# A change to a kernel

A Trainium2 kernel in raw Bass. Each change is traced through the code before it is run; then its result is given, and at the end why.

## The inputs

From the reference program:

~~~python
D_MODEL = 1024
BATCH = 1
SEQ = 256
DEPTH = 1
D_MIX = D_MODEL
HEAD_DIM = 64
SB_HEADS = 8
SB_WIDTH = SB_HEADS * HEAD_DIM
SG_HEADS = 8
SG_WIDTH = SG_HEADS * HEAD_DIM
D_IN = 3 * SB_WIDTH + 2 * SG_WIDTH
CHUNK = 128
Q_BLOCK = 128
N_GROUPS = 4
EXPERTS_PER_GROUP = 8
TOP_K = 2
D_EXPERT = 512
EPS = 1e-6
DA_HEADS = 4
DA_DIM = 64
NSA_HEADS = 8
NSA_GROUPS = 2
NSA_DIM = 64
NSA_CMP_BLOCK = 32
NSA_SEL_BLOCK = 64
NSA_TOPN = 16
NSA_WINDOW = 512
NSA_CMP_HIDDEN = 256
MEM_LEN = 256
CA_HEADS = 4
CA_DIM = 128
PEER_HEADS = 8
PEER_NKEYS = 128
PEER_EXPERTS = PEER_NKEYS * PEER_NKEYS
PEER_DKEY = 256
PEER_TOPK = 16
PEER_CHUNK = 128
DA_QK = DA_HEADS * 2 * DA_DIM
DA_V = DA_HEADS * 2 * DA_DIM
NSA_Q = NSA_HEADS * NSA_DIM
NSA_KV = 6 * NSA_GROUPS * NSA_DIM
NSA_G = NSA_HEADS * 3
IN_SIZES = (DA_QK, DA_QK, DA_V, NSA_Q, NSA_KV, NSA_G, D_MODEL, D_MODEL)
IN_TOTAL = DA_QK * 2 + DA_V + NSA_Q + NSA_KV + NSA_G + 2 * D_MODEL
_drawn_inputs = setup_inputs
def setup_inputs(seed=0):
    out = dict(first_inputs(seed))
    for name, value in second_inputs(seed + 1).items():
        if name != "x":
            out[name + "_2"] = value
    return out
def setup_inputs(seed=0):
    import zlib
    import numpy as np
    out = dict(_drawn_inputs(seed))
    spreads = {}
    factors = {'sg_norm_g': 4.612,
     'b_spatial': 3.265,
     'sb_out_norm_g': 3.105,
     'sg_out_norm_g': 3.976,
     'ffn_norm_g': 2.678,
     'b_router_group': 4.22,
     'b_router_expert': 4.327,
     'norm_mix_2': 4.17,
     'diff_subln_2': 5.756,
     'nsa_cmp_pos_2': 3.514,
     'nsa_ck_w1_2': 2.689,
     'nsa_ck_w2_2': 2.679,
     'norm_cross_2': 8.0,
     'norm_mem_2': 8.0,
     'norm_ffn_2': 45.961,
     'norm_final_2': 8.027}
    for name, (base, spread) in spreads.items():
        noise = np.random.default_rng([zlib.crc32(name.encode()), seed]).standard_normal(out[name].shape)
        drawn = base * np.exp(spread * noise) if base else spread * noise
        out[name] = __import__('jax').numpy.asarray(drawn.astype(out[name].dtype))
    for name, factor in factors.items():
        out[name] = (out[name] * factor).astype(out[name].dtype)
    return out
~~~

## The kernel

This version passes the check below. Parts that the changes do not touch are left out, as marked.

~~~python
from contextlib import ExitStack
import concourse.bass as bass
from concourse import mybir
F32 = mybir.dt.float32
F32R = mybir.dt.float32r
U32 = mybir.dt.uint32
ALU = mybir.AluOpType
ACT = mybir.ActivationFunctionType
AX = mybir.AxisListType.X
EPS = 1e-6
SLOTS = 64
D = 1024
# ... lines 13 to 18 left out
class Steps:
    def __init__(self, sem, names):
        self.sem, self.names, self.count = sem, list(names), 0
        self.value = {n: i + 1 for i, n in enumerate(self.names)}
        assert len(self.value) == len(self.names)
    def up(self, name):
        assert self.names[self.count] == name, (self.names[self.count], name)
        self.count += 1
        return self.sem, 1
    def at(self, name):
        return self.sem, self.value[name]
    def end(self):
        return self.sem, len(self.names)
class Own:
    def __init__(self, sem):
        self.sem, self.count = sem, 0
    def up(self):
        self.count += 1
        return self.sem, 1
    def at(self):
        return self.sem, self.count
class Bump:
    def __init__(self, t, lo, hi):
        self.t, self.at, self.hi = t, lo, hi
# ... lines 43 to 49 left out
def program(nc, x, const, small, rows, w_in, w_sp, w_out, w_r, w_gate, w_up, w_down, mem, w_in2, ck1, ck2,
            w_a, w_b, w_out2, w_cq, w_ckv, w_co, w_pq, subk, uv, gp, fin2, out):
    with ExitStack() as ctx:
# ... lines 53 to 59 left out
        def sem(name):
            return ctx.enter_context(nc.semaphore(name))
        AR = sb("AR", [128, 8 * 4096])
# ... lines 63 to 70 left out
        ST = sb("ST", [128, 64])
# ... lines 72 to 94 left out
        def P(b, n=1):
            return PSt[:, b * 512:(b + n) * 512]
# ... lines 97 to 111 left out
        ring = [sem(f"ring{i}") for i in range(10)]
# ... lines 113 to 144 left out
        def high_quarters(act, name, steps, quarters=range(4), landed=None):
            act.wait_ge(*(landed or arrived(name)))
            w, hi = raw(name), HI[loads[name][2]][:, :]
            for k in quarters:
                cs = slice(1024 * k, 1024 * k + 1024)
                act.activation(hi[:, cs], w[:, cs], ACT.Copy).then_inc(*steps.up(f"{name}.{k}"))
        def low_quarters(eng, name, highs, steps, quarters=range(4)):
            w, hi, lo = raw(name), HI[loads[name][2]][:, :], LO[loads[name][1]][:, :]
            for k in quarters:
                cs = slice(1024 * k, 1024 * k + 1024)
                eng.wait_ge(*highs.at(f"{name}.{k}"))
                eng.tensor_tensor(lo[:, cs], w[:, cs], hi[:, cs].bitcast(F32), ALU.subtract).then_inc(*steps.up(f"{name}.{k}"))
        def mm(pe, o, l, r, start, stop):
            return pe.matmul(o, l, r, start=start, stop=stop, skip_group_check=True)
        wm_set = sem("wm_set")
# ... lines 160 to 170 left out
        def turned(pe, name, X, o, m, lows=None, xlows=None, tag=None):
            wh, wl = halves_of(name)
            ms = slice(m * 128, m * 128 + 128)
# ... lines 174 to 180 left out
        def turned_pair(pe, name, X, lows, xlows, tag, steps, bank):
            wh, wl = halves_of(name)
            for c in range(8):
# ... lines 184 to 186 left out
                for m in range(2):
                    ms = slice(m * 128, m * 128 + 128)
# ... lines 189 to 197 left out
        def tokens(pe, name, X, o, tt, lows=None, xlows=None, tag=None, ncol=512):
# ... lines 199 to 207 left out
        def matvec(pe, o, lhs, rhs, n):
            for c in range(n):
                t = mm(pe, o, lhs(c), rhs(c), c == 0, c == n - 1)
            return t
# ... lines 212 to 220 left out
        def turn_act(act, X, gain, steps, tag, turned, name, cs=range(8)):
# ... lines 222 to 226 left out
        def turn_dve(dve, X, gain, highs, steps, tag, cs=range(8)):
            for c in cs:
                if c % 2 == 0:
                    dve.wait_ge(*highs.at(f"{tag}{c + 1}"))
                dve.scalar_tensor_tensor(X[1][:, c, :], chunk(c), 1.0 if gain is None else gain[:, c:c + 1],
                                         X[0][:, c, :].bitcast(F32), ALU.mult, ALU.subtract).then_inc(*steps.up(f"{tag}{c}"))
# ... lines 233 to 240 left out
        rms = Steps(sem("rms"), ["half", "x", "vg", "mixg", "mixb", "ffn", "end1", "o", "mem", "c0", "s0", "c1", "s1", "end2a", "end2b"])
# ... lines 242 to 246 left out
        own, a_own = Own(sem("dve_own")), Own(sem("act_own"))
# ... lines 248 to 250 left out
        ld_in0 = sem("ld_in0")
        ld_x, ld_id, ld_sm, ld_co, ld_rw, ld_wr, ld_ws = (sem(f"ld_{n}") for n in ("x", "id", "sm", "co", "rw", "wr", "ws"))
        gated, broken = [f"m{c}" for c in range(4, 8)], fours("m")
        a_pe = Steps(sem("a_pe"), [*split_steps("turn"), *fours("q"), *fours("k"), "z0", "z1", "z2", *twos("g"), *twos("u"),
                                   "sum0", "sum1", "sum2", "space", *twos("v"), "turn2.2", "turn2.3", "pv", "turn2.0", "turn2.1",
                                   "r00", "r01", "r10", "r11"])
        a_act = Steps(sem("a_act"), ["sq", "xs0", "in0.0", *eights("x"), "in0.1", "in0.2", "in0.3", *split_steps("in1"), *fours("q"),
# ... lines 258 to 260 left out
        a_dve = Steps(sem("a_dve"), ["ss", "mean", "xs1", "in0.0", *eights("x"), "in0.1", "in0.2", "in0.3", *split_steps("in1"),
# ... lines 262 to 264 left out
                                     *split_steps("out1"), "meanb", "msb", *broken, "r00", "r01", "r10", "r11"])
        a_pool = Steps(sem("a_pool"), ["ws"])
        wk = Bump(Wk, 0, 9200)
        w2 = Bump(AR, 6 * 4096, 8 * 4096)
# ... lines 269 to 277 left out
        def mixers_sp(sp):
# ... lines 279 to 293 left out
            for name, step in (("eu0", "k3"), ("out0", "g1"), ("out1", "u1"), ("ed0", "v1"), ("eu2", "turn2.1"), ("eg1", "r01"),
                               ("ed1", "r01"), ("eu1", "r11"), ("eg2", "r11")):
                sp.wait_ge(*a_pe.at(step))
                load_piece(sp, name, 2 if name in ("out0", "out1") else len(load_order))
        def mixers_pe(pe):
# ... lines 299 to 315 left out
            for b, (kt, qt) in enumerate(blocks):
                for h in range(8):
                    r = slice(64 * (h % 2), 64 * (h % 2) + 64)
# ... lines 319 to 355 left out
            for h in range(8):
                i = h % 2 * 4 + h // 2
                cs = slice(h * 64, h * 64 + 64)
                mm(pe, P(0)[:, cs], A[:, 0, i, :], AV[:, 0, cs], True, True)
                mm(pe, P(1)[:, cs], A[:, 1, i, :], AV[:, 0, cs], True, False)
                t = mm(pe, P(1)[:, cs], A[:, 2, i, :], AV[:, 1, cs], False, True)
# ... lines 362 to 443 left out
        def mixers_dve(dve):
            zeros = AR[:, 6 * 4096:6 * 4096 + 128]
# ... lines 446 to 543 left out
        m_dve_names += ["r00", "r01", "r10", "r11", "g0", "g1", "mean1", "mean2"]
        m_pe, m_act, m_dve = Steps(sem("m_pe"), m_pe_names), Steps(sem("m_act"), m_act_names), Steps(sem("m_dve"), m_dve_names)
        f_pe, f_act, f_dve = sem("f_pe"), sem("f_act"), sem("f_dve")
        f_ld = [sem(f"f_ld{i}") for i in range(3)]
        wk = Bump(Wk, 0, 4800)
        w2 = Bump(AR, 6 * 4096, 8 * 4096)
        XGH = rounded("XGH", "AR", 6 * 4096 + 6144, 2048)
        halves = tuple(v[:, :].rearrange("p (t d) -> p t d", t=2) for v in (XGH, XHt))
        NE = [RW[:, 256 * c if c < 2 else 1024 + 256 * c:][:, 0:256] for c in range(4)]
        SQ = [AR[:, at:at + 512] for at in range(7 * 4096 + 2048, 8 * 4096, 512)]
# ... lines 554 to 579 left out
        YL = rounded("YL", "AR", w2.at, 1024)[:, :].rearrange("p (b n) -> p b n", b=2)
# ... lines 581 to 604 left out
        def turned_rows(j, tt, k):
            bank = tt if j == 0 or k >= 2 else 2 + tt
            at = 128 * (k % 2 if j else k)
            return P(bank)[:, at:at + 128]
# ... lines 609 to 612 left out
        def logits_pe(pe, tt, cs):
            for c in cs:
# ... lines 615 to 622 left out
        def experts_pe(pe):
# ... lines 624 to 628 left out
            pe.wait_ge(*a_dve.at("r11"))
# ... lines 630 to 654 left out
            def add(ex):
# ... lines 656 to 659 left out
                for tt in range(2):
                    for j in range(2):
                        r = slice(64 * j, 64 * j + 64)
# ... lines 663 to 728 left out
        def experts_act(act):
# ... lines 730 to 733 left out
            def rows(j, tt, name, step, ks):
                act.wait_ge(*m_pe.at(f"{step}{tt}"))
                for k in ks:
# ... lines 737 to 849 left out
        def experts_dve(dve):
# ... lines 851 to 854 left out
            def lows(tt):
                dve.wait_ge(*m_act.at(f"xh{tt}"))
                by_chunk = lambda v: v.rearrange("p (c n) -> p c n", c=8)
                dve.scalar_tensor_tensor(by_chunk(halves[1][:, tt, :]), H[:, tt, :].rearrange("p (n c) -> p c n", c=8), ST[:, tt:tt + 1],
                                         by_chunk(halves[0][:, tt, :].bitcast(F32)), ALU.mult, ALU.subtract).then_inc(*m_dve.up(f"xl{tt}"))
# ... lines 860 to 883 left out
            dve.tensor_scalar(crf, rkf, float(SLOTS), None, ALU.is_ge).then_inc(*m_dve.up("rest0"))
# ... lines 885 to 892 left out
            for ex in range(32):
# ... lines 894 to 905 left out
                dve.scalar_tensor_tensor(YL[:, b, :], P(6), SLOT_GATE[:, b:b + 1], YH[:, b, :].bitcast(F32), ALU.mult,
                                         ALU.subtract).then_inc(*m_dve.up(f"ys{ex}"))
# ... lines 908 to 915 left out
        rest_at = Bump(AR, 6 * 4096, 8 * 4096)
# ... lines 917 to 919 left out
        rest_places = [AR[:, 2 * 4096:3 * 4096], AR[:, 3 * 4096:4 * 4096], Wk[:, 4800:8896]]
# ... lines 921 to 937 left out
        def rest_pe(pe):
            pe.wait_ge(*m_dve.at("r11"))
            g, u, d = (v.rearrange("p (c n) -> p c n", c=c) for v, c in zip(rest_places, (8, 8, 4)))
            for ex in range(32):
                for tt in range(2):
# ... lines 943 to 947 left out
                    matvec(pe, P(4 + 2 * tt), x8, lambda c: g[:, c, :], 8).then_inc(f_pe, 1)
                    pe.wait_ge(f_ld[1], 16 * (ex + 1))
                    matvec(pe, P(5 + 2 * tt), x8, lambda c: u[:, c, :], 8).then_inc(f_pe, 1)
# ... lines 951 to 973 left out
        def rest_dve(dve):
            with overflowed(dve):
# ... lines 976 to 982 left out
                dve.wait_ge(*m_dve.at("r11"))
# ... lines 984 to 988 left out
        GAINED = AR[:, 6 * 4096:6 * 4096 + 2048].rearrange("p (t d) -> p t d", t=2)
# ... lines 990 to 1080 left out
        b_pe, b_act, b_dve = Steps(sem("b_pe"), b_pe_names), Steps(sem("b_act"), b_act_names), Steps(sem("b_dve"), b_dve_names)
        b_pool = Steps(sem("b_pool"), ["h0", "h1", "kp"])
        ld_c2 = sem("ld_c2")
        wk = Bump(Wk, 0, 9200)
        w2 = Bump(AR, 6 * 4096, 8 * 4096)
# ... lines 1086 to 1107 left out
        SGA = w2(2048, "p (t n) -> p t n", t=2)
# ... lines 1109 to 1111 left out
        tiles = ((0, slice(0, 128)), (1, slice(128, 384)))
        MM = RW[:, :].rearrange("p (t d) -> p t d", t=2)
        MX2 = tuple(rounded(n, "AR", at, 2048)[:, :].rearrange("p (c t) -> p c t", c=8)
                    for n, at in (("MH", 6 * 4096), ("ML", 6 * 4096 + 2048)))
        junk = AR[:, 6 * 4096 + 1024:6 * 4096 + 3072].rearrange("p (t d) -> p t d", t=2)
        ld_mem, ld_bd = sem("ld_mem"), sem("ld_bd")
        def mixers2_sp(sp):
# ... lines 1119 to 1125 left out
            for name, step in (("b4", b_pe.at("q3")), ("b5", b_pe.at("k3")),
# ... lines 1127 to 1129 left out
                               ("cq", b_pe.at("mk3")), ("co", b_pe.at("mk3")), ("o20", b_pe.at("mv1")), ("pq0", b_pe.at("mv1"))):
# ... lines 1131 to 1134 left out
        def score_of(n):
            if n < 8:
                return slice(64 * (n % 2), 64 * (n % 2) + 64), bq, bk, n // 2, n // 2, float(2.0 ** (-2.0 * (n // 2 + 1)))
            j, h = (n - 8) // 8, head_of(n)
            return slice(64 * (h // 4), 64 * (h // 4) + 64), qB, kV, h % 4, 2 + j, float(2.0 ** -(h + 1.0))
# ... lines 1140 to 1147 left out
        def mixers2_pe(pe):
            def row_turned(tt, c):
                return tr(pe, chunk(c)[:, tt * 128:tt * 128 + 128], H[:, tt, c::8])
            pe.wait_ge(*m_dve.at("r01"))
            for c in range(4):
                row_turned(0, c)
            pe.wait_ge(*m_dve.at("r11"))
# ... lines 1155 to 1174 left out
            for name, tag, bank, before in (("b3", "qb", 0, "q"), ("b4", "kv", 2, "k")):
                for m in range(4):
# ... lines 1177 to 1179 left out
                    turned(pe, name, X2, P(bank + m % 2)[:, 0:256], m, *((b_dve,) if m == 0 else ())).then_inc(*b_pe.up(f"{tag}{m}"))
# ... lines 1181 to 1183 left out
            def piece_pe(i):
                if i in (1, 2):
# ... lines 1186 to 1191 left out
                    for l in range(16 * i - 16, 16 * i):
                        q = slice(32 * (l % 4), 32 * (l % 4) + 32)
                        for b in range(2):
                            r = slice(64 * b, 64 * b + 64)
# ... lines 1196 to 1203 left out
                elif i == 5:
                    pe.wait_ge(*b_act.at("hid"))
                    pe.wait_ge(ld_c2, 16)
                    for g in range(2):
                        r = slice(64 * g, 64 * g + 64)
# ... lines 1209 to 1216 left out
                elif i == 9:
                    pe.wait_ge(*b_dve.at("bd"))
                    for tt in range(2):
                        for h in range(8):
                            r = slice(64 * (h // 4), 64 * (h // 4) + 64)
# ... lines 1222 to 1233 left out
            def values(n):
                p = PT[:, n % 4, :]
                pe.wait_ge(*b_act.at(f"pt{n}"))
                if n < 8:
                    cs = slice(n // 2 * 128, n // 2 * 128 + 128)
                    mm(pe, P(4)[:, cs], p[:, 0:128], VA[:, 0, cs], True, True)
                    mm(pe, P(5)[:, cs], p[:, 128:256], VA[:, 0, cs], True, False)
                    t = mm(pe, P(5)[:, cs], p[:, 256:384], VA[:, 1, cs], False, True)
                    t.then_inc(*b_pe.up(f"val{n}"))
                else:
# ... lines 1244 to 1246 left out
                    vs = [slice(128 * j + 64 * g, 128 * j + 64 * g + 64) for g in range(2)]
# ... lines 1248 to 1257 left out
            def unit_pe(n):
                kind, k, (c0, c1) = unit_part(n)
                xs = slice(k % 2 * 128, k % 2 * 128 + 128) if kind else None
# ... lines 1261 to 1328 left out
        def mixers2_act(act):
# ... lines 1330 to 1375 left out
            def gate_out(k):
                j, tt = k // 2, k % 2
                act.wait_ge(*b_pe.at(f"g{j}{tt}"))
                act.activation((SGA, SGB)[j // 2][:, tt, (j % 2) * 512:(j % 2) * 512 + 512], P(3), ACT.Copy, scale=ST[:, 2 + tt:3 + tt]).then_inc(*b_act.up(f"g{j}{tt}"))
            for n in range(27):
                for i in (n, n + 1) if n < 24 and n % 2 == 0 else ():
                    for tt, cs in tiles:
                        act.wait_ge(*b_dve.at(f"mx{i}.{tt}"))
                        t = act.activation(S4[:, i % 4, cs], S4[:, i % 4, cs], ACT.Exp, bias=bmx[:, i, tt:tt + 1],
# ... lines 1385 to 1432 left out
        def mixers2_dve(dve):
            dve.wait_ge(*m_dve.at("r11"))
# ... lines 1435 to 1450 left out
            def evac(dst, tag, banks, ms, scale=1.0):
                for m in ms:
# ... lines 1453 to 1468 left out
            dve.tensor_scalar(lm[:, 4:5], lm[:, 3:4], lm[:, 2:3], -0.2, ALU.subtract, ALU.add).then_inc(*own.up())
# ... lines 1470 to 1483 left out
            def piece_dve(i):
# ... lines 1485 to 1491 left out
                elif i == 10:
                    dve.wait_ge(*b_pe.at("score"))
                    for g in range(2):
                        dve.tensor_tensor(SC[:, :, 4 * g:4 * g + 4, :].rearrange("p t h c -> p t (h c)"),
                                          P(6 + g)[:, 0:64].rearrange("p (t a) -> p t a", t=2),
                                          co["cmpb"].rearrange("p (t a) -> p t a", t=2)[:, :, 32 * g:32 * g + 32], ALU.add).then_inc(
                            *b_dve.up(f"cs{g}"))
# ... lines 1499 to 1501 left out
                    dve.tensor_tensor(scf, scf, bc(csf[0].unsqueeze(2), [128, 16, 8]), ALU.subtract).then_inc(*b_dve.up("csub"))
# ... lines 1503 to 1518 left out
            def weights(n):
                if n < 8:
# ... lines 1521 to 1525 left out
                    for tt, cs in tiles:
                        t = scaled(dve, S4[:, (n + 1) % 4, cs], S4[:, (n + 1) % 4, cs], den[:, n + 1, tt:tt + 1])
                    t.then_inc(*own.up())
                    dve.wait_ge(*own.at())
                    for tt, cs in tiles:
                        t = dve.scalar_tensor_tensor(S4[:, n % 4, cs], S4[:, n % 4, cs], den[:, n, tt:tt + 1], S4[:, (n + 1) % 4, cs],
                                                     ALU.mult, ALU.add)
                    t.then_inc(*b_dve.up(f"w{n}"))
                else:
# ... lines 1535 to 1541 left out
                    for tt, cs in tiles:
                        t = scaled(dve, S4[:, n % 4, cs], S4[:, n % 4, cs], den[:, n, tt:tt + 1])
                    t.then_inc(*b_dve.up(f"w{n}"))
            for n in range(27):
                for m in to_weigh(n - 2) if n % 2 == 0 else ():
                    weights(m)
                for i in (n, n + 1) if n < 24 and n % 2 == 0 else ():
# ... lines 1549 to 1558 left out
                    for tt, cs in tiles:
                        dve.tensor_reduce(bmx[:, i, tt:tt + 1], s[:, cs], AX, ALU.max, negate=True).then_inc(*b_dve.up(f"mx{i}.{tt}"))
# ... lines 1561 to 1586 left out
                elif n in (16, 17):
                    for c in range(4 * n - 64, 4 * n - 60):
                        if c % 2 == 0:
                            dve.wait_ge(*b_act.at(f"y{c + 1}"))
                        dve.scalar_tensor_tensor(MX2[1][:, c, :], memory_chunk(c), sm["g_mem"][:, c:c + 1], MX2[0][:, c, :].bitcast(F32),
                                                 ALU.mult, ALU.subtract).then_inc(*b_dve.up(f"y{c}"))
                if low_step(n) in HIGHS:
                    low_quarters(dve, HIGHS[low_step(n)][0], b_act, b_dve, HIGHS[low_step(n)][1])
        def mixers2_pool(pool):
            rstd_pool(pool, m_dve.at("mean2"), "end1", 0, 4)
            pool.wait_ge(*rms.at("end1"))
            pool.wait_ge(*b_dve.at("b1.3"))
            for tt in range(2):
                pool.tensor_scalar(H[:, tt, :], GAINED[:, tt, :], ST[:, tt:tt + 1], None, ALU.mult).then_inc(*b_pool.up(f"h{tt}"))
            pool.wait_ge(*b_dve.at("kv3.e"))
            pool.wait_ge(*b_pool.at("h1"))
            pool.memset(KP[:, 16:32, :], 0.0).then_inc(*b_pool.up("kp"))
# ... lines 1604 to 1616 stand in the diff
                     26: "s30", 29: "qp01", 30: "s01", 33: "qp11", 34: "s11", 37: "qp21", 38: "s21", 41: "qp31", 42: "s31"}
        CHAIN_DVE = {7: "meanc1", 11: "neg1", 13: "soft1", 21: "w1", 25: "means1"}
        k_pe, k_act = Steps(sem("k_pe"), CHAIN_PE.values()), Steps(sem("k_act"), CHAIN_ACT.values())
        k_dve = Steps(sem("k_dve"), CHAIN_DVE.values())
        p_act = Steps(sem("p_act"), ["exp01", *(f"exp{n}" for n in range(1, 8))])
        p_dve_names = ["best00", "idx00", "sub00", "gates00", "idx01", "sub01", "gates01"]
        for n in range(1, 8):
            p_dve_names += [f"idx{n}", *(["apart7"] if n == 7 else []), f"sub{n}", f"gates{n}"]
        p_dve = Steps(sem("p_dve"), p_dve_names)
        ld_sk, ld_gp, ld_fin, st_out = sem("ld_sk"), sem("ld_gp"), sem("ld_fin"), sem("st_out")
        ckT = Wk[:, 1024:2048].rearrange("p (m t) -> p m t", m=4)
        CV = Wk[:, 3072:4096].rearrange("p (t n) -> p t n", t=2)
        XT = [Wk[:, at:at + 1024].rearrange("p (c t) -> p c t", c=8) for at in (4096, 5120)]
# ... lines 1630 to 1634 left out
        S = AR[:, 6 * 4096:7 * 4096].rearrange("p (a n) -> p a n", a=32)
        at7 = 7 * 4096
        JUNK = [AR[:, at7:at7 + 1024], AR[:, at7 + 1024:at7 + 2048]]
        CPT = [v.rearrange("p (m h n) -> p m h n", m=2, h=4) for v in JUNK]
        OT = AR[:, at7:at7 + 512].rearrange("p (h t) -> p h t", h=4)
        GC = AR[:, at7 + 512:at7 + 1024].rearrange("p (n j) -> p n j", j=16)
        CS4 = [AR[:, at7 + 2048 + 1024 * t:at7 + 3072 + 1024 * t].rearrange("p (h n) -> p h n", h=4) for t in range(2)]
        GA, GB = (AR[:, at7 + 2048 + 512 * k:at7 + 2560 + 512 * k].rearrange("p (n j) -> p n j", j=16) for k in range(2))
        FO = AR[:, 6 * 4096:6 * 4096 + 2048].rearrange("p (t d) -> p t d", t=2)
        JUNKE = AR[:, at7 + 3072:at7 + 4096]
        b0 = Bump(CO, 128, 1488)
        b1 = Bump(RW, 0, 2048)
        TS = b0(512, "p (a k) -> p a k", a=32)
        TF = b0(512, "p (a k) -> p a k", a=32)
        TIi = b0(64, "p (a k) -> p a k", a=4).bitcast(U32)
        IDX = b0(256).bitcast(U32)
        IDU, IDV = (b0(8).bitcast(U32) for _ in range(2))
# ... lines 1652 to 1664 left out
        tsv, tfv = (v.rearrange("p (t h c) k -> p t h c k", t=2, c=2) for v in (TS, TF))
        spans = ((0, 1), (1, 2), (2, 3), (3, 4), (4, 5), (5, 8), (8, 16))
        csc = float(128 ** -0.5)
        SGS = (SGA, SGB)
        def turn_half_pe(pe, src, banks, o):
            for c in range(8):
                t = tr(pe, P(banks[c // 4])[:, (c % 4) * 128:(c % 4) * 128 + 128], src[:, c::8])
            t.then_inc(*o)
        def turned_chunk(banks, c):
            return P(banks[c // 4])[:, (c % 4) * 128:(c % 4) * 128 + 128]
# ... lines 1675 to 1684 stand in the diff
                t = mm(pe, P(bank)[:, m * 128:m * 128 + 128], QP[:, m, :], SKS[:, 4 * ui + m, :], True, True)
            return t
        def scores_pe(pe, banks):
            for h in range(4):
                t = mm(pe, P(banks[h // 2])[:, (h % 2) * 256:(h % 2) * 256 + 256], cqT[:, h, :], ckT[:, h, :], True, True)
# ... lines 1690 to 1695 left out
        def memory_pe(pe, tt, bank):
            for h in range(4):
                o = P(bank)[:, h * 128:h * 128 + 128]
# ... lines 1699 to 1701 left out
        def cross_out_pe(pe, j, bank):
            w = raw("co").rearrange("p (c n) -> p c n", c=4)
            return matvec(pe, P(bank), lambda c: OT[:, c, :], lambda c: w[:, c, j * 512:j * 512 + 512], 4)
        def branch_pe(pe, v, tt, j, bank, cs=range(4)):
            o, w = ((OAT, "wa"), (OBT, "wb"))["ab".index(v)]
            ws = raw(w).rearrange("p (c n) -> p c n", c=4)
            for c in cs:
                t = mm(pe, P(bank), o[:, c, tt * 128:tt * 128 + 128], ws[:, c, j * 512:j * 512 + 512], c == 0, c == 3)
            return t
        def chunks_evac(act, tt, banks, gain, cs):
            for c in cs:
                t = act.activation(XT[tt][:, c, :], turned_chunk(banks, c), ACT.Copy, scale=1.0 if gain is None else gain[:, c:c + 1])
            return t
        def chunks_evac_dve(dve, tt, banks, gain, cs):
            for c in cs:
                t = dve.tensor_copy(XT[tt][:, c, :], turned_chunk(banks, c)) if gain is None else scaled(
                    dve, XT[tt][:, c, :], turned_chunk(banks, c), gain[:, c:c + 1])
# ... lines 1719 to 1733 left out
        def keys_evac(act, ui, tt, bank, ms):
            m0, m1 = ms[0], ms[-1] + 1
            return act.activation(S[:, tt * 16 + 4 * ui + m0:tt * 16 + 4 * ui + m1, :],
                                  P(bank)[:, m0 * 128:m1 * 128].rearrange("p (m n) -> p m n", n=128), ACT.Copy, scale=ST[:, 42 + tt:43 + tt])
        def queries_evac(act, bank, ms):
            m0, m1 = ms[0], ms[-1] + 1
            return act.activation(QP[:, m0:m1, :], P(bank)[:, m0 * 128:m1 * 128].rearrange("p (m t) -> p m t", t=128), ACT.Copy)
        def added(dve, tt, j, bank):
            h = H[:, tt, 512 * j:512 * j + 512]
            return dve.tensor_tensor(h, P(bank), h, ALU.add)
# ... lines 1744 to 1750 left out
        def halves_pe(pe):
# ... lines 1752 to 1760 left out
            pe.wait_ge(*l_dve.at("sb00"))
            branch_pe(pe, "b", 1, 0, 6, range(2))
            pe.wait_ge(*l_dve.at("sx01"))
            turn_half_pe(pe, SGA[:, 0, :], (2, 3), l_pe.up("tx0"))
            branch_pe(pe, "b", 1, 0, 6, range(2, 4)).then_inc(*l_pe.up("b10"))
            pe.wait_ge(*l_act.at("x0"))
            pe.wait_ge(*l_dve.at("x0"))
# ... lines 1768 to 1772 left out
            pe.wait_ge(*l_dve.at("h01"))
            turn_half_pe(pe, H[:, 0, :], (2, 3), l_pe.up("tz0"))
            branch_pe(pe, "a", 1, 0, 0, range(1, 2))
            pe.wait_ge(*l_act.at("z0"))
            pe.wait_ge(*l_dve.at("z0"))
            pe.wait_ge(*arrived("cq"))
            heads_pe(pe, "cq", 0, 4, range(4)).then_inc(*l_pe.up("cq0"))
            pe.wait_ge(*l_act.at("cqt0"))
# ... lines 1781 to 1783 left out
            pe.wait_ge(*l_dve.at("soft0"))
            maps_turned_pe(pe, 0, (4, 5)).then_inc(*l_pe.up("pt0"))
            branch_pe(pe, "a", 1, 1, 1, range(1))
            pe.wait_ge(*l_act.at("cpt0"))
            memory_pe(pe, 0, 2).then_inc(*l_pe.up("pv0"))
            branch_pe(pe, "a", 1, 1, 1, range(1, 2))
            pe.wait_ge(*l_act.at("ot0"))
            pe.wait_ge(*arrived("co"))
            cross_out_pe(pe, 0, 3).then_inc(*l_pe.up("w00"))
            cross_out_pe(pe, 1, 4).then_inc(*l_pe.up("w10"))
            branch_pe(pe, "a", 1, 1, 1, range(2, 3))
            pe.wait_ge(*l_dve.at("w10"))
            turn_half_pe(pe, H[:, 0, :], (5, 2), l_pe.up("tp0"))
            branch_pe(pe, "a", 1, 1, 1, range(3, 4)).then_inc(*l_pe.up("a11"))
            pe.wait_ge(*l_act.at("p0"))
# ... lines 1799 to 1816 stand in the diff
                act.activation(g[:, tt, :], g[:, tt, :], ACT.Sigmoid).then_inc(*l_act.up(f"sig{tt}{v}"))
        def halves_act(act):
            sigmoids(act, 1)
            act.wait_ge(*l_pe.at("tx0"))
            chunks_evac(act, 0, (2, 3), None, range(4)).then_inc(*l_act.up("x0"))
            act.wait_ge(*l_pe.at("tz0"))
            chunks_evac(act, 0, (2, 3), sm["g_cross"], range(4)).then_inc(*l_act.up("z0"))
            square_sum(act, H[:, 0, :], JUNK[0], ST[:, 40:41]).then_inc(*l_act.up("sqc0"))
            act.wait_ge(*l_pe.at("cq0"))
            act.activation(cqT, P(4).rearrange("p (m t) -> p m t", m=4), ACT.Copy).then_inc(*l_act.up("cqt0"))
            act.wait_ge(*l_dve.at("neg0"))
            softmax_act(act, 0, (2, 3)).then_inc(*l_act.up("soft0"))
            act.wait_ge(*l_pe.at("pt0"))
            for m in range(2):
                t = act.activation(CPT[0][:, m], P(4 + m).rearrange("p (h t) -> p h t", h=4), ACT.Copy)
            t.then_inc(*l_act.up("cpt0"))
            act.wait_ge(*l_pe.at("pv0"))
            act.activation(OT, P(2).rearrange("p (h t) -> p h t", h=4), ACT.Copy).then_inc(*l_act.up("ot0"))
            act.wait_ge(*l_pe.at("tp0"))
            chunks_evac(act, 0, (5, 2), sm["g_peer"], range(4)).then_inc(*l_act.up("p0"))
# ... lines 1837 to 1853 stand in the diff
                cs = slice(j * 512, j * 512 + 512)
                dve.wait_ge(*l_act.at(f"sig{tt}1"))
                for v in range(2):
                    g, c = SGS[v], "ab"[v]
                    dve.wait_ge(*l_pe.at(f"{c}{tt}{j}"))
                    dve.tensor_tensor(g[:, tt, cs], g[:, tt, cs], P(banks[v]), ALU.mult).then_inc(*l_dve.up(f"s{c}{tt}{j}"))
                dve.wait_ge(*l_dve.at(f"sb{tt}{j}"))
                dve.tensor_tensor(SGA[:, tt, cs], SGA[:, tt, cs], SGB[:, tt, cs], ALU.add).then_inc(*l_dve.up(f"sx{tt}{j}"))
# ... lines 1862 to 1864 left out
            chunks_evac_dve(dve, 0, (2, 3), None, range(4, 8)).then_inc(*l_dve.up("x0"))
            dve.wait_ge(*b_pool.at("h1"))
            for j in range(2):
                dve.wait_ge(*l_pe.at(f"r{j}0"))
                added(dve, 0, j, 4 + j).then_inc(*l_dve.up(f"h0{j}"))
            dve.wait_ge(*l_pe.at("tz0"))
            chunks_evac_dve(dve, 0, (2, 3), sm["g_cross"], range(4, 8)).then_inc(*l_dve.up("z0"))
            dve.wait_ge(*l_act.at("sqc0"))
            mean(dve, ST[:, 40:41], D).then_inc(*l_dve.up("meanc0"))
            dve.wait_ge(*l_pe.at("sc0"))
            softmax_max_dve(dve, 0, (2, 3)).then_inc(*l_dve.up("max0"))
            dve.wait_ge(*rms.at("c0"))
            dve.wait_ge(*l_dve.at("max0"))
            softmax_neg_dve(dve, 0).then_inc(*l_dve.up("neg0"))
            dve.wait_ge(*l_act.at("soft0"))
            dve.reciprocal(cden, cden).then_inc(*l_dve.up("den0"))
            dve.wait_ge(*l_dve.at("den0"))
            softmax_scale_dve(dve, 0).then_inc(*l_dve.up("soft0"))
            branch(1, 0, (0, 6))
            for j in range(2):
                dve.wait_ge(*l_pe.at(f"w{j}0"))
                added(dve, 0, j, 3 + j).then_inc(*l_dve.up(f"w{j}0"))
            dve.wait_ge(*l_pe.at("tp0"))
            chunks_evac_dve(dve, 0, (5, 2), sm["g_peer"], range(4, 8)).then_inc(*l_dve.up("p0"))
            dve.wait_ge(*l_act.at("sqs0"))
            mean(dve, ST[:, 42:43], D).then_inc(*l_dve.up("means0"))
            branch(1, 1, (1, 7))
            dve.tensor_tensor(ID64, ident[:, 0:64], ident[:, 64:128], ALU.add).then_inc(*l_dve.up("id64"))
        def halves_pool(pool):
            rstd_pool(pool, l_dve.at("meanc0"), "c0", 40, 41)
            rstd_pool(pool, l_dve.at("means0"), "s0", 42, 43)
        dotted, diags, summed = sem("dotted"), sem("diags"), sem("summed")
# ... lines 1897 to 1905 stand in the diff
                assert len(RING) == LENT_PLACE
                free = [len(RING)] + free
                RING.append(LENT)
            if g == LENT_UNTIL:
                free.remove(LENT_PLACE)
            if g in GROWS:
                slot, step = GROWS[g]
# ... lines 1913 to 1917 left out
        g_in = [sem(f"g_in{k}") for k in range(17)]
# ... lines 1919 to 1928 left out
        g_second = [sem(f"g_second{k}") for k in range(17)]
# ... lines 1930 to 1939 left out
        def peer_sp(sp):
            sp.wait_ge(*k_pe.at("cq1b"))
            load_piece(sp, "pq3")
            sp.wait_ge(*k_pe.at("q30b"))
# ... lines 1944 to 1954 left out
        def by_quarters(pe, tt, diag, rows, start, stop):
            for r in range(2):
                ps = slice(64 * r, 64 * r + 64)
# ... lines 1958 to 1975 left out
        def chain_pe(pe, name):
            if name == "tz1":
                pe.wait_ge(*l_dve.at("h11"))
                turn_half_pe(pe, H[:, 1, :], (1, 2), k_pe.up("tz1"))
            elif name in ("cq1a", "cq1b"):
                pe.wait_ge(*k_act.at("z1"))
                heads_pe(pe, "cq", 1, 0, TWO[name[-1]]).then_inc(*k_pe.up(name))
            elif name == "sc1":
                pe.wait_ge(*k_act.at("cqt1"))
                scores_pe(pe, (1, 2)).then_inc(*k_pe.up("sc1"))
            elif name == "pt1":
                pe.wait_ge(*k_dve.at("soft1"))
                maps_turned_pe(pe, 1, (1, 2)).then_inc(*k_pe.up("pt1"))
            elif name == "pv1":
                pe.wait_ge(*k_act.at("cpt1"))
                memory_pe(pe, 1, 1).then_inc(*k_pe.up("pv1"))
            elif name in ("w1a", "w1b"):
                j = "ab".index(name[-1])
                pe.wait_ge(*k_act.at("ot1"))
                cross_out_pe(pe, j, 1 + j).then_inc(*k_pe.up(name))
            elif name == "tp1":
                pe.wait_ge(*k_dve.at("w1"))
                turn_half_pe(pe, H[:, 1, :], (1, 2), k_pe.up("tp1"))
            elif name[0] == "q":
                ui, tt = unit_of(name[:3])
# ... lines 2001 to 2007 stand in the diff
                    pe.wait_ge(*k_act.at({"q30": "qp20", "q01": "qp30"}.get(name[:3], f"qp{ui - 1}1")))
                pe.wait_ge(*arrived(f"pq{ui}"))
                heads_pe(pe, f"pq{ui}", tt, 0, TWO[name[-1]]).then_inc(*k_pe.up(name))
            else:
                ui, tt = unit_of(name)
                pe.wait_ge(*k_act.at(f"qp{ui}{tt}"))
                if name != "key10":
                    pe.wait_ge(*k_act.at({"key20": "s10", "key30": "s20", "key01": "s30"}.get(name, f"s{ui - 1}1")))
# ... lines 2016 to 2021 stand in the diff
                    chain_pe(pe, CHAIN_PE[b])
                if b == TOTAL_AT + 1:
                    total_pe(pe, 0)
                if len(SIZES) - 8 <= b < len(SIZES) - 3:
                    spare(pe, 7, 8)
            total_pe(pe, 1)
        lent_summed = 1 + max(g for g in range(256) if place_of[g] == LENT_PLACE)
# ... lines 2029 to 2051 left out
        def chain_act(act, name):
            if name == "z1":
                act.wait_ge(*k_pe.at("tz1"))
                chunks_evac(act, 1, (1, 2), sm["g_cross"], range(8))
                square_sum(act, H[:, 1, :], JUNK[1], ST[:, 41:42]).then_inc(*k_act.up("z1"))
            elif name == "cqt1":
                act.wait_ge(*k_pe.at("cq1b"))
# ... lines 2059 to 2062 left out
            elif name == "cpt1":
                act.wait_ge(*k_pe.at("pt1"))
# ... lines 2065 to 2067 left out
            elif name == "ot1":
                act.wait_ge(*k_pe.at("pv1"))
                act.activation(OT, P(1).rearrange("p (h t) -> p h t", h=4), ACT.Copy).then_inc(*k_act.up("ot1"))
            elif name == "p1":
                act.wait_ge(*k_pe.at("tp1"))
                chunks_evac(act, 1, (1, 2), sm["g_peer"], range(8))
                square_sum(act, H[:, 1, :], JUNK[1], ST[:, 43:44]).then_inc(*k_act.up("p1"))
            elif name[0] == "q":
                ui, tt = unit_of(name)
                act.wait_ge(*k_pe.at(f"q{ui}{tt}b"))
                queries_evac(act, 0, range(4)).then_inc(*k_act.up(name))
            else:
                ui, tt = unit_of(name)
                act.wait_ge(*k_pe.at(f"key{ui}{tt}"))
# ... lines 2082 to 2084 left out
                keys_evac(act, ui, tt, 3, range(4)).then_inc(*k_act.up(name))
# ... lines 2086 to 2090 left out
        def peer_act(act):
            act.wait_ge(*l_dve.at("id64"))
# ... lines 2093 to 2125 left out
        batches = Own(dotted)
# ... lines 2127 to 2141 left out
        def chain_dve(dve, name):
# ... lines 2143 to 2145 left out
            elif name == "neg1":
                dve.wait_ge(*k_pe.at("sc1"))
# ... lines 2148 to 2156 left out
            elif name == "w1":
                dve.wait_ge(*k_pe.at("w1b"))
# ... lines 2159 to 2172 left out
        def pairs(dve, n, f, nh, first, second, third):
            tt, ui = n // 4, n % 4
            a0, h0, w = tt * 16 + 4 * ui + 2 * f, tt * 8 + 2 * ui + f, 16 * nh
            hs, ks = slice(2 * ui + f, 2 * ui + f + nh), slice(16 * f, 16 * f + w)
            bf, row, i1, i2, df = BF[:, ks], ROW[:, ks], I1[:, ks], I2[:, ks], DF[:, f:f + nh, :]
            ga, gb, gc = (v[:, ks, :] for v in (GA, GB, GC))
# ... lines 2179 to 2188 left out
            dve.tensor_copy(TF[:, a0:a0 + 2 * nh, :], TIi[:, a0 % 4:a0 % 4 + 2 * nh, :]).then_inc(*own.up())
            first(dve)
            dve.wait_ge(*own.at())
            dve.tensor_tensor(df[:, :, 1:16], tfv[:, tt, hs, 0, 1:16], tfv[:, tt, hs, 0, 0:15], ALU.subtract)
# ... lines 2193 to 2197 left out
            dve.tensor_tensor(ga, bc(bf.unsqueeze(2), [128, w, 16]), bc(co["pst"].unsqueeze(1), [128, w, 16]), ALU.is_ge).then_inc(*own.up())
# ... lines 2199 to 2206 left out
            dve.tensor_tensor(row, bf, row, ALU.subtract).then_inc(*own.up())
# ... lines 2208 to 2215 left out
        def apart(dve, k0, at, w, name):
# ... lines 2217 to 2219 left out
            dve.scalar_tensor_tensor(IDU[:, at:at + w], I1[:, k0:k0 + w], 256.0, ROW[:, k0:k0 + w], ALU.mult, ALU.add)
            dve.scalar_tensor_tensor(IDV[:, at:at + w], I1[:, k0:k0 + w], 256.0, BF[:, k0:k0 + w], ALU.mult, ALU.add).then_inc(
                *p_dve.up(name))
        def shifted(dve, n):
            dve.tensor_tensor(group_of(BG, n), group_of(BS, n), bc(group_of(BS, n)[:, :, 0:1], [128, 2, 16]), ALU.subtract).then_inc(
                *p_dve.up(f"sub{n}"))
        def select(dve, n):
            a0 = n // 4 * 16 + 4 * (n % 4)
            for half in range(2):
                dve.wait_ge(*keys_at(n))
                top16(dve, S, TS, TIi, [a0 + 2 * half, a0 + 2 * half + 1], dots if n > 1 else nothing, 4)
                dots(dve)
            pairs(dve, n, 0, 2, dots, dots, dots)
            dve.scalar_tensor_tensor(IDX[:, 32 * n:32 * n + 32], I1, 128.0, I2, ALU.mult, ALU.add).then_inc(*p_dve.up(f"idx{n}"))
            if n == 7:
                apart(dve, 24, 0, 8, "apart7")
            shifted(dve, n)
        def best_first(dve):
            dve.scalar_tensor_tensor(IDX[:, 0:1], TIi[:, 0, 0:1], 128.0, TIi[:, 1, 0:1], ALU.mult, ALU.add).then_inc(*p_dve.up("best00"))
        def select_first(dve, h):
# ... lines 2240 to 2246 stand in the diff
            dve.tensor_tensor(g, s, bc(s[:, :, 0:1], [128, 1, 16]), ALU.subtract).then_inc(*p_dve.up(f"sub0{h}"))
        def gates_first(dve, h):
            v = group_of(BG, 0)[:, h:h + 1, :]
            dve.wait_ge(*(p_act if h else l_act).at(f"exp0{h}"))
            dve.tensor_reduce(gs[:, 0, h:h + 1], v, AX, ALU.add).then_inc(*own.up())
# ... lines 2252 to 2266 left out
        e_pe, e_act = Steps(sem("e_pe"), ["total0", "total1"]), Steps(sem("e_act"), ["sq0", "sq1"])
        e_dve = Steps(sem("e_dve"), [f"{k}{t}{r}" for t in range(2) for k, r in (("mean", ""), ("out", 0), ("out", 1))])
# ... lines 2269 to 2275 left out
                c = 44 + 2 * t + r
                dve.scalar_tensor_tensor(FO[:, t, 512 * r:512 * r + 512], sums_at(t, r), ST[:, c:c + 1], FIN, ALU.mult, ALU.mult).then_inc(
                    *e_dve.up(f"out{t}{r}"))
        def peer_dve(dve):
            select_first(dve, 0)
# ... lines 2281 to 2286 stand in the diff
            gates_first(dve, 0)
            select_first(dve, 1)
            shifted_first(dve, 1)
            dve.wait_ge(*l_pe.at("r11"))
            added(dve, 1, 1, 2).then_inc(*l_dve.up("h11"))
# ... lines 2292 to 2298 left out
                gates(dve, n)
            while batches.count < len(SIZES):
                dots(dve)
                if batches.count == SCALED_AT:
                    dve.wait_ge(ld_fin, 32)
# ... lines 2304 to 2309 stand in the diff
                if part == "v":
                    c = g - 248
                    pool.indirect_dma_start(RING[k][:, 1024:2048], None, uv2, bass.IndirectOffsetOnAxis(ap=IDV[:, c:c + 1], axis=0)).then_inc(
                        g_second[k], 16)
# ... lines 2314 to 2320 stand in the diff
                if g == 248:
                    pool.wait_ge(*p_dve.at("apart7"))
                if g == 22:
                    rstd_pool(pool, k_dve.at("meanc1"), "c1", 41, 42)
                if g == 56:
                    rstd_pool(pool, k_dve.at("means1"), "s1", 43, 44)
# ... lines 2327 to 2332 left out
                if part == "u":
                    c = g - 248
                    pool.indirect_dma_start(RING[k][:, 0:1024], None, uv2, bass.IndirectOffsetOnAxis(ap=IDU[:, c:c + 1], axis=0)).then_inc(
                        g_in[k], 16)
                else:
                    pool.indirect_dma_start(RING[k], None, uv, bass.IndirectOffsetOnAxis(ap=IDX[:, g:g + 1], axis=0)).then_inc(g_in[k], 16)
# ... lines 2339 to 2471 left out
~~~

## The check

Each version is built for the chip and then run in the instruction-level simulator with its race detector on. The run must end, and the outputs must be finite and agree with the reference within bounds. A version can fail by a data race, a semaphore race, a deadlock, NaN or inf, wrong values, a read of memory that it has not written, or a refusal by the build. The simulator fills memory that was never written with NaN and refuses most reads of bytes that still belong to an earlier tile.

## Change 1, to the kernel above

~~~diff
--- before.py
+++ after.py
@@ -1604,13 +1604,13 @@
             rstd_pool(pool, b_dve.at("omean"), "o", 16, 24)
             rstd_pool(pool, b_dve.at("meanm"), "mem", 24, 26)
         l_pe = Steps(sem("l_pe"), ["a00", "a01", "b00", "b01", "tx0", "b10", "r00", "r10", "tz0", "cq0", "sc0", "a10", "b11",
-                                   "pt0", "pv0", "w00", "w10", "tp0", "a11", "q00a", "q00b", "key00a", "q00c", "key00b", "tx1", "r01", "r11"])
+                                   "pt0", "pv0", "w00", "w10", "tp0", "a11", "q00a", "key00a", "q00b", "tx1", "q00c", "r01", "key00b", "r11"])
         l_act = Steps(sem("l_act"), ["sig00", "sig01", "sig10", "sig11", "x0", "z0", "sqc0", "cqt0", "soft0", "cpt0", "ot0", "p0", "sqs0",
-                                     "qp00a", "qp00b", "s00a", "qp00c", "s00b", "x1", "exp00"])
+                                     "qp00a", "s00a", "qp00b", "x1", "qp00c", "s00b", "exp00"])
         l_dve = Steps(sem("l_dve"), ["sa00", "sb00", "sx00", "sa01", "sb01", "sx01", "x0", "h00", "h01", "z0", "meanc0", "max0", "neg0",
                                      "den0", "soft0", "sa10", "sb10", "sx10", "w00", "w10", "p0", "means0", "sa11", "sb11", "sx11", "id64",
                                      "h10", "h11"])
-        CHAIN_PE = {0: "q10a", 1: "q10b", 2: "key10", 3: "tz1", 5: "cq1a", 6: "cq1b", 8: "sc1", 9: "q20a", 10: "q20b", 12: "key20", 13: "pt1",
+        CHAIN_PE = {-1: "q10a", 1: "q10b", 2: "key10", 3: "tz1", 5: "cq1a", 6: "cq1b", 8: "sc1", 9: "q20a", 10: "q20b", 12: "key20", 13: "pt1",
                     15: "pv1", 17: "w1a", 18: "w1b", 21: "tp1", 22: "q30a", 23: "q30b", 25: "key30", 26: "q01a", 27: "q01b", 29: "key01",
                     30: "q11a", 31: "q11b", 33: "key11", 34: "q21a", 35: "q21b", 37: "key21", 38: "q31a", 39: "q31b", 41: "key31"}
         CHAIN_ACT = {2: "qp10", 3: "s10", 5: "z1", 8: "cqt1", 11: "soft1", 12: "qp20", 13: "s20", 15: "cpt1", 17: "ot1", 23: "p1", 25: "qp30",
@@ -1675,10 +1675,11 @@
         def out_pe(pe, name, tt, bank):
             w = raw(name).rearrange("p (c n) -> p c n", c=8)
             return matvec(pe, P(bank), lambda c: XT[tt][:, c, :], lambda c: w[:, c, :], 8)
-        def heads_pe(pe, name, tt, bank, ms):
+        def heads_pe(pe, name, tt, bank, ms, cs=range(8)):
             w = raw(name).rearrange("p (c n) -> p c n", c=8)
             for m in ms:
-                t = matvec(pe, P(bank)[:, m * 128:m * 128 + 128], lambda c: w[:, c, m * 128:m * 128 + 128], lambda c: XT[tt][:, c, :], 8)
+                for c in cs:
+                    t = mm(pe, P(bank)[:, m * 128:m * 128 + 128], w[:, c, m * 128:m * 128 + 128], XT[tt][:, c, :], c == 0, c == 7)
             return t
         def keys_pe(pe, ui, bank, ms):
             for m in ms:
@@ -1799,18 +1800,19 @@
             pe.wait_ge(*l_dve.at("p0"))
             pe.wait_ge(*arrived("pq0"))
             heads_pe(pe, "pq0", 0, 0, (0, 1)).then_inc(*l_pe.up("q00a"))
-            heads_pe(pe, "pq0", 0, 3, (2,)).then_inc(*l_pe.up("q00b"))
+            heads_pe(pe, "pq0", 0, 3, (2,), range(2))
             pe.wait_ge(*l_act.at("qp00a"))
             pe.wait_ge(ld_sk, 16)
             keys_pe(pe, 0, 5, (0, 1)).then_inc(*l_pe.up("key00a"))
+            heads_pe(pe, "pq0", 0, 3, (2,), range(2, 8)).then_inc(*l_pe.up("q00b"))
+            pe.wait_ge(*l_dve.at("sx11"))
+            turn_half_pe(pe, SGA[:, 1, :], (6, 7), l_pe.up("tx1"))
             pe.wait_ge(*l_act.at("qp00b"))
             heads_pe(pe, "pq0", 0, 3, (3,)).then_inc(*l_pe.up("q00c"))
-            pe.wait_ge(*l_act.at("qp00c"))
-            keys_pe(pe, 0, 2, (2, 3)).then_inc(*l_pe.up("key00b"))
-            pe.wait_ge(*l_dve.at("sx11"))
-            turn_half_pe(pe, SGA[:, 1, :], (0, 3), l_pe.up("tx1"))
             pe.wait_ge(*l_act.at("x1"))
             out_pe(pe, "o20", 1, 1).then_inc(*l_pe.up("r01"))
+            pe.wait_ge(*l_act.at("qp00c"))
+            keys_pe(pe, 0, 0, (2, 3)).then_inc(*l_pe.up("key00b"))
             out_pe(pe, "o21", 1, 2).then_inc(*l_pe.up("r11"))
         def sigmoids(act, tt):
             for v, g in enumerate(SGS):
@@ -1837,17 +1839,17 @@
             square_sum(act, H[:, 0, :], JUNK[0], ST[:, 42:43]).then_inc(*l_act.up("sqs0"))
             act.wait_ge(*l_pe.at("q00a"))
             queries_evac(act, 0, (0, 1)).then_inc(*l_act.up("qp00a"))
-            act.wait_ge(*l_pe.at("q00b"))
-            queries_evac(act, 3, (2,)).then_inc(*l_act.up("qp00b"))
             act.wait_ge(*l_pe.at("key00a"))
             act.wait_ge(*rms.at("s0"))
             keys_evac(act, 0, 0, 5, (0, 1)).then_inc(*l_act.up("s00a"))
+            act.wait_ge(*l_pe.at("q00b"))
+            queries_evac(act, 3, (2,)).then_inc(*l_act.up("qp00b"))
+            act.wait_ge(*l_pe.at("tx1"))
+            chunks_evac(act, 1, (6, 7), None, range(8)).then_inc(*l_act.up("x1"))
             act.wait_ge(*l_pe.at("q00c"))
             queries_evac(act, 3, (3,)).then_inc(*l_act.up("qp00c"))
             act.wait_ge(*l_pe.at("key00b"))
-            keys_evac(act, 0, 0, 2, (2, 3)).then_inc(*l_act.up("s00b"))
-            act.wait_ge(*l_pe.at("tx1"))
-            chunks_evac(act, 1, (0, 3), None, range(8)).then_inc(*l_act.up("x1"))
+            keys_evac(act, 0, 0, 0, (2, 3)).then_inc(*l_act.up("s00b"))
             exp_first_act(act, 0, l_act)
         def halves_dve(dve):
             def branch(tt, j, banks):
@@ -1897,9 +1899,9 @@
         def two_of(slot):
             v = AR[:, slot * 4096:slot * 4096 + 4096] if slot < 6 else {7: XN, 9: EX8}[slot][:, :]
             return [v[:, 0:2048], v[:, 2048:4096]]
-        GROWS = {0: (2, l_pe.at("a11")), 2: (1, l_pe.at("r01")), 5: (7, l_pe.at("r11")), 46: (4, k_pe.at("w1b")), 62: (5, k_pe.at("q01b")),
+        GROWS = {0: (2, l_pe.at("a11")), 3: (1, l_pe.at("r01")), 5: (7, l_pe.at("r11")), 46: (4, k_pe.at("w1b")), 62: (5, k_pe.at("q01b")),
                  72: (3, k_pe.at("q11b")), 82: (9, k_pe.at("q21b")), 92: (0, k_pe.at("q31b"))}
-        LENT, LENT_FROM, LENT_UNTIL, LENT_PLACE = AR[:, 6 * 4096 + 2048:7 * 4096], 4, 50, 4
+        LENT, LENT_FROM, LENT_UNTIL, LENT_PLACE = AR[:, 6 * 4096 + 2048:7 * 4096], 2, 50, 2
         RING, place_of, free, first_wait = [], [], [], {}
         for g in range(256):
             if g == LENT_FROM:
@@ -2001,7 +2003,7 @@
                 if tt:
                     pe.wait_ge(*k_act.at("p1"))
                 if ui == 1 and tt == 0:
-                    pe.wait_ge(*l_act.at("x1"))
+                    pe.wait_ge(*l_act.at("s00b"))
                 elif ui == 2 and tt == 0:
                     pe.wait_ge(*k_act.at("cqt1"))
                 else:
@@ -2016,6 +2018,7 @@
                 keys_pe(pe, ui, 3, range(4)).then_inc(*k_pe.up(name))
         def peer_pe(pe):
             pe.wait_ge(*l_dve.at("id64"))
+            chain_pe(pe, CHAIN_PE[-1])
             for b in range(len(SIZES)):
                 add_rows_pe(pe, b)
                 if b in CHAIN_PE:
@@ -2240,7 +2243,7 @@
             dve.wait_ge(*l_act.at("s00" + "ab"[h]))
             top16(dve, S, TS, TIi, [2 * h, 2 * h + 1], nothing, 4, nothing if h else best_first)
             pairs(dve, 0, h, 1, *((dots, dots) if h else (nothing, nothing)), nothing)
-            ks = slice(16 * h if h else 1, 16 * h + 16)
+            ks = slice(16 * h if h else 2, 16 * h + 16)
             dve.scalar_tensor_tensor(IDX[:, ks], I1[:, ks], 128.0, I2[:, ks], ALU.mult, ALU.add).then_inc(*p_dve.up(f"idx0{h}"))
         def shifted_first(dve, h):
             g, s = (group_of(v, 0)[:, h:h + 1, :] for v in (BG, BS))
@@ -2281,6 +2284,7 @@
             dve.wait_ge(ld_gp, 16)
             dve.wait_ge(*rms.at("s0"))
             shifted_first(dve, 0)
+            dve.wait_ge(*l_act.at("x1"))
             tokens_dve(dve, 0)
             dve.wait_ge(*l_pe.at("r01"))
             added(dve, 1, 0, 1).then_inc(*l_dve.up("h10"))
@@ -2304,6 +2308,19 @@
                     out_dve(dve, 0)
             mean_dve(dve, 1)
             out_dve(dve, 1)
+        p_pool = Own(sem("p_pool"))
+        def second_best(pool):
+            i, j, a, b = TIi[:, 0, :], TIi[:, 1, :], TS[:, 0, :], TS[:, 1, :]
+            here, there, more = (ST[:, k:k + 1] for k in (61, 62, 63))
+            pool.tensor_tensor(more, a[:, 1:2], b[:, 0:1], ALU.add).then_inc(*p_pool.up())
+            pool.scalar_tensor_tensor(here, i[:, 0:1], 128.0, j[:, 1:2], ALU.mult, ALU.add)
+            pool.scalar_tensor_tensor(there, i[:, 1:2], 128.0, j[:, 0:1], ALU.mult, ALU.add).then_inc(*p_pool.up())
+            pool.wait_ge(*p_pool.at())
+            pool.scalar_tensor_tensor(more, a[:, 0:1], b[:, 1:2], more, ALU.add, ALU.is_ge)
+            pool.tensor_tensor(here, here, there, ALU.subtract).then_inc(*p_pool.up())
+            pool.wait_ge(*p_pool.at())
+            pool.scalar_tensor_tensor(IDX[:, 1:2], here, more, there, ALU.mult, ALU.add).then_inc(*p_pool.up())
+            pool.wait_ge(*p_pool.at())
         def peer_pool(pool):
             for part, g in QUEUE:
                 k = place_of[g]
@@ -2314,7 +2331,9 @@
                     continue
                 if g == 0:
                     pool.wait_ge(*p_dve.at("best00"))
-                elif g in (1, 16):
+                elif g == 1:
+                    second_best(pool)
+                elif g in (2, 16):
                     pool.wait_ge(*p_dve.at(f"idx0{g // 16}"))
                 elif g % 32 == 0:
                     pool.wait_ge(*p_dve.at(f"idx{g // 32}"))
~~~

### Trace

Step 1. Hunks in order.
- `l_pe`: tail now "q00a", "key00a", "q00b", "tx1", "q00c", "r01", "key00b", "r11".
- `l_act`: tail now "qp00a", "s00a", "qp00b", "x1", "qp00c", "s00b", "exp00".
- `CHAIN_PE`: key 0 for "q10a" becomes -1.
- `heads_pe`: takes a chunk range `cs`.
- `halves_pe`: q00b (bank 3) is split round key00a; tx1 goes from banks (0,3) to (6,7); key00b goes from bank 2 to bank 0.
- `halves_act`: same reordering.
- Ring: slot 1 grows at g=3; LENT from g=2 at place 2.
- Chain: q10a waits for s00b.
- `peer_pe`: q10a before `add_rows_pe(pe, 0)`.
- DVE: IDX for head 0 starts at column 2; new wait for x1 before `tokens_dve`.
- Pool: `second_best` writes IDX[:, 1:2], scratch ST columns 61 to 63, semaphore `p_pool`.

Step 2. Name order against `Steps.up`. PE emits q00a, key00a, q00b, tx1, q00c, r01, key00b, r11, as listed. ACT emits qp00a, s00a, qp00b, x1, qp00c, s00b, then `exp_first_act`, as listed. `CHAIN_PE.values()` begins with "q10a", and `chain_pe(pe, CHAIN_PE[-1])` runs first. No assertion fires.

Step 3. Split accumulation. The call with `range(2)` issues c=0 (start) and c=1 to P(3)[:, 256:384]; the call with `range(2, 8)` issues c=2..7 with start false and stop at c=7. Could a start in between clear bank 3's bits? Only `keys_pe(pe, 0, 5, (0, 1))` stands between, in bank 5. Starts clear one bank only, as the Trainium skill's PSUM page has it, so the partial sum survives. With the default range, each m still runs c=0..7 before the next m. q00c starts in bank 3 at m=3 only after `l_act.at("qp00b")`, when m=2 has been copied.

Step 4. Banks 6 and 7. b10 (bank 6) and b11 (bank 7) are read by DVE in `branch(1, 0, (0, 6))` and `branch(1, 1, (1, 7))`. tx1 waits for sx11, after both reads. ACT reads banks 6 and 7 in x1. The body of `tokens_dve` is not printed; the added `dve.wait_ge(*l_act.at("x1"))` puts it after that read. PE's next possible users of these banks follow PE's own wait for x1.

Step 5. Bank 0. q00a is copied by qp00a. key00b starts after `l_act.at("qp00c")`, a higher count than qp00a. ACT reads P(0)[:, 256:512] in s00b. q10a writes P(0) next and its wait is now `l_act.at("s00b")`. q10b is on the same branch. That closes bank 0.

Step 6. Banks 1, 2, 3, 5. r01 in bank 1 follows sx11, hence DVE's read of a11. r11 in bank 2: its last tenant is tp0, drained by both p0 steps, which PE waited for. key10 in bank 3 waits for qp10, which ACT issues after qp00c. Bank 5: s00a is a lower count than the s00b waited for before the first add.

Step 7. QP. key00b reads QP 2 and 3; qp10 overwrites them after k_pe q10b, which PE completes after key00b. XT[1] is written by x1 after tx1, itself after sx11, as before; z1 overwrites it only after tz1, behind r11.

Step 8. Deadlock. ACT s00a needs rms s0, fed by means0, which DVE issues before `branch(1, 1, ...)`. PE waits for sx11, which needs a11 and b11, both already issued. x1 needs tx1; qp00c needs q00c, issued before PE's wait for x1. s00b needs key00b, which needs no DVE step beyond sx11. DVE waits for x1 with sub00 already signalled, so exp00 can follow. q10a at -1 needs s00b and pq1; the load of pq1 is in left-out lines, but no new k_pe step used to come before q10a. No cycle in the printed lines.

Step 9. Ring. g=0 gives places 0, 1. g=2: `len(RING) == LENT_PLACE` is 2 == 2, LENT takes g=2. g=3 adds places 3, 4 behind r01; g=5 adds 5, 6 behind r11. The total is seven as before. The recycling lines are left out, as is whether place 2 is free at g=50.

Step 10. Does LENT, offsets 2048 to 4096 of the last two slots of AR, still hold something? Formerly g=4 came after the wait for r01; now g=2 has only a11, best00 and idx00. The candidate is SGA row 1, read by tx1, which idx00 does not cover. SGA's exact offset is not printed. Row 1 cannot lie under the part of S that s00a writes (before tx1), JUNK[0], or CS4[0]. JUNK[1] at offset 5120 is first used by z1, and an SGA at 4096 with its rows under JUNK[0] and JUNK[1] fits every printed lifetime. That layout is inferred, not shown; row 1 in LENT would be a race. PE readers up to a11 and DVE work up to idx00 are covered.

Step 11. `second_best` values. more = a1+b0; here = 128·i0+j1; there = 128·i1+j0. Then more = (a0+b1 >= a1+b0), here -= there, IDX = here·more + there. The second best of sorted pair sums is one of those two. Indices stay below 16384, exact in fp32. A tie takes (0,1), presumably the earlier candidate; the pair order is not printed.

Step 12. `second_best` ordering. best00 was waited at g=0. `best_first` reads TIi[:, 0, 0:1] and TIi[:, 1, 0:1], so the first top-8 results of both rows, element 1 among them, are there. Pool waits for `p_pool` at 2, 3 and 4. `here` and the second `more` carry no increment, but a later Pool instruction does; each core takes instructions in order, so completion on all cores covers them. All operands have the same partitions. The gather for g=1 follows the last wait.

Step 13. Overlap and legality. DVE now writes IDX[:, 2:16] and column 0; Pool writes column 1. TIi rows 0 and 1 are rewritten in `select(1)`, after dots consumed early gathers, which follow `second_best`. Operands are SBUF, as Pool needs. The Trainium skill does not say that Pool refuses the two-operator form. Other users of ST 61 to 63 are not visible; printed uses reach 47.

Step 14. Forecast. No printed line yields a failure. The riskiest access is the g=2 gather into LENT before r01, held by idx00 and a11 together with the inferred place of SGA; next is the Pool arithmetic, closed by its waits on `p_pool`. A pass is the likelier result, with a data race as the main alternative.

Verdict before the run: it passes the check (chance of passing: 77 in 100).

### Result

The version was refused by the build.

~~~text
ValueError: I-15263: Engine Pool is invalid for TensorScalarPtr instruction. Must be DVE. A scalar_tensor_tensor runs only on the Vector engine (DVE), and the compiler refuses the program. Use nc.vector.scalar_tensor_tensor
  line 2391, in program: @block.gpsimd
  line 2397, in _: peer_pool(pool)
  line 2335, in peer_pool: second_best(pool)
  line 2316, in second_best: pool.scalar_tensor_tensor(here, i[:, 0:1], 128.0, j[:, 1:2], ALU.mult, ALU.add)
~~~

## Trying a fix

The build refuses a TensorScalarPtr instruction on engine Pool: `pool.scalar_tensor_tensor(here, i[:, 0:1], 128.0, j[:, 1:2], ALU.mult, ALU.add)`, reached through `second_best(pool)` in `peer_pool`. The message says that this form runs only on the Vector engine. Change 1 added `second_best`, and all four of its `scalar_tensor_tensor` calls have the fault; the first one met stops the build. Step 13 raised the form but let it stand. A repair has to compute column 1 of `IDX` on DVE, still before `idx00`, so that the gather of g=1 stays early. `best_first` already reads `TIi[:, 0, 0:1]` and `TIi[:, 1, 0:1]` on DVE there. The arithmetic can follow it, with waits on `own` and a step `best01` for Pool. Splitting it into other Pool operations would rest on more unproven forms.

~~~diff
--- before.py
+++ after.py
@@ -1620,5 +1620,5 @@
         k_dve = Steps(sem("k_dve"), CHAIN_DVE.values())
         p_act = Steps(sem("p_act"), ["exp01", *(f"exp{n}" for n in range(1, 8))])
-        p_dve_names = ["best00", "idx00", "sub00", "gates00", "idx01", "sub01", "gates01"]
+        p_dve_names = ["best00", "best01", "idx00", "sub00", "gates00", "idx01", "sub01", "gates01"]
         for n in range(1, 8):
             p_dve_names += [f"idx{n}", *(["apart7"] if n == 7 else []), f"sub{n}", f"gates{n}"]
@@ -2240,4 +2240,14 @@
         def best_first(dve):
             dve.scalar_tensor_tensor(IDX[:, 0:1], TIi[:, 0, 0:1], 128.0, TIi[:, 1, 0:1], ALU.mult, ALU.add).then_inc(*p_dve.up("best00"))
+            i, j, a, b = TIi[:, 0, :], TIi[:, 1, :], TS[:, 0, :], TS[:, 1, :]
+            here, there, more = (ST[:, k:k + 1] for k in (61, 62, 63))
+            dve.tensor_tensor(more, a[:, 1:2], b[:, 0:1], ALU.add).then_inc(*own.up())
+            dve.scalar_tensor_tensor(here, i[:, 0:1], 128.0, j[:, 1:2], ALU.mult, ALU.add).then_inc(*own.up())
+            dve.scalar_tensor_tensor(there, i[:, 1:2], 128.0, j[:, 0:1], ALU.mult, ALU.add).then_inc(*own.up())
+            dve.wait_ge(*own.at())
+            dve.scalar_tensor_tensor(more, a[:, 0:1], b[:, 1:2], more, ALU.add, ALU.is_ge).then_inc(*own.up())
+            dve.tensor_tensor(here, here, there, ALU.subtract).then_inc(*own.up())
+            dve.wait_ge(*own.at())
+            dve.scalar_tensor_tensor(IDX[:, 1:2], here, more, there, ALU.mult, ALU.add).then_inc(*p_dve.up("best01"))
         def select_first(dve, h):
             dve.wait_ge(*l_act.at("s00" + "ab"[h]))
@@ -2309,17 +2319,4 @@
             mean_dve(dve, 1)
             out_dve(dve, 1)
-        p_pool = Own(sem("p_pool"))
-        def second_best(pool):
-            i, j, a, b = TIi[:, 0, :], TIi[:, 1, :], TS[:, 0, :], TS[:, 1, :]
-            here, there, more = (ST[:, k:k + 1] for k in (61, 62, 63))
-            pool.tensor_tensor(more, a[:, 1:2], b[:, 0:1], ALU.add).then_inc(*p_pool.up())
-            pool.scalar_tensor_tensor(here, i[:, 0:1], 128.0, j[:, 1:2], ALU.mult, ALU.add)
-            pool.scalar_tensor_tensor(there, i[:, 1:2], 128.0, j[:, 0:1], ALU.mult, ALU.add).then_inc(*p_pool.up())
-            pool.wait_ge(*p_pool.at())
-            pool.scalar_tensor_tensor(more, a[:, 0:1], b[:, 1:2], more, ALU.add, ALU.is_ge)
-            pool.tensor_tensor(here, here, there, ALU.subtract).then_inc(*p_pool.up())
-            pool.wait_ge(*p_pool.at())
-            pool.scalar_tensor_tensor(IDX[:, 1:2], here, more, there, ALU.mult, ALU.add).then_inc(*p_pool.up())
-            pool.wait_ge(*p_pool.at())
         def peer_pool(pool):
             for part, g in QUEUE:
@@ -2333,5 +2330,5 @@
                     pool.wait_ge(*p_dve.at("best00"))
                 elif g == 1:
-                    second_best(pool)
+                    pool.wait_ge(*p_dve.at("best01"))
                 elif g in (2, 16):
                     pool.wait_ge(*p_dve.at(f"idx0{g // 16}"))
~~~

The refused form is now issued only from DVE, where the kernel already uses it on the same tiles. `best00`, `best01`, `idx00` match the order of the calls, and each dependent operation follows a wait on `own`. The left-out body of `top16` likely tolerates extra increments of `own`. The refusal hid everything dynamic: the early gather into `LENT` and the use of `ST` columns 61 to 63 could still race. A pass remains likelier than a failure. Chance of passing: 69 in 100.

The patched version passed the check.

The pass confirms that the four calls are accepted on DVE and that, with `best01` as its wait, the g=1 gather raised no race and the outputs agreed; on a chip it was not run. The patch cures the fault. It gives up running this arithmetic on Pool: DVE takes it, with two waits, before `idx00`. The forecast's "on the same tiles" holds in print for `TIi` and `IDX`, not for `TS` or `ST` columns 61 to 63. That `top16` tolerates the increments was a guess. That element 1 of the `TS` and `TIi` rows is ready when `best_first` runs also rests on left-out lines of `top16`. The sentence that a repair "has to" compute column 1 on DVE was too strong: the message refuses only this form, and the printed kernel issues `tensor_scalar` on Pool.

## Why change 1 failed

The deciding rule is that `scalar_tensor_tensor`, the form with a scalar and a second tensor, runs only on the Vector engine. The build's message is its source here. Before the change, every printed call of this form was issued on `dve`, and the gather of g=1 waited for `idx00`, which DVE computed. Waits cannot make the form legal on Pool; issuing it from DVE can.

On a chip. The build refuses this version, so no program exists and nothing reaches a chip.

The trace in hindsight. Step 13 is the first false one. It passed the operands with "Operands are SBUF, as Pool needs" and then let the "two-operator form" stand because it knew of no refusal. Memory placement was checked; whether the instruction exists on that engine was not. Step 14 rests on it and is false too: "No printed line yields a failure" and Pool arithmetic "closed by its waits on `p_pool`" overlook that ordering has no bearing on legality.

The printed code gave a warning. Every `scalar_tensor_tensor` call printed in the starting kernel is issued on `dve`, while the printed Pool code uses `tensor_scalar`, `memset` and `indirect_dma_start`. The calls in `second_best` were the first printed ones on Pool. That pattern does not prove the rule, but it marked them as the riskiest new thing, above the `LENT` placement that step 14 put first. The patched version keeps that placement and passed.

Step 12 reasoned about the order of a sequence that the build does not accept; the results do not show its ordering argument false, since the patched version no longer runs the sequence on Pool.

To carry over. When a change moves arithmetic to Pool, check each instruction name against what that engine accepts, apart from whether its operands lie in SBUF: `scalar_tensor_tensor` is refused on Pool, while the same arithmetic issued from DVE passed, with a step on which Pool waits.
